# A change to a kernel

A Trainium2 kernel in Tile. Each change is traced through the code before it is run; then its result is given, and at the end why.

## The inputs

From the reference program:

~~~python
D_MODEL = 1024
BATCH = 1
SEQ = 512
DEPTH = 1
CHUNK = 64
N_MEM = 256
EPS = 1e-6
NEG_INF = -1e30
N_NORMS = 6
BRANCH_DIM = D_MODEL // 2
N_BRANCH = 3
HEAD_DIM = 64
A_Q_HEADS = BRANCH_DIM // HEAD_DIM
A_KV_HEADS = 2
A_GROUP = A_Q_HEADS // A_KV_HEADS
A_Q_DIM = A_Q_HEADS * HEAD_DIM
A_KV_DIM = A_KV_HEADS * HEAD_DIM
WINDOW = 128
WINDOW_CHUNKS = WINDOW // CHUNK
ATT_BLOCK = 128
SGU_CHUNK = 128
SGU_GROUPS = 4
SGU_DIM = BRANCH_DIM
SGU_GROUP_DIM = SGU_DIM // SGU_GROUPS
POOL_WINDOWS = (2, 4, 8, 16)
POOL_GROUPS = 4
POOL_DIM = BRANCH_DIM
POOL_GROUP_DIM = POOL_DIM // POOL_GROUPS
IN_SIZES = (A_Q_DIM, A_KV_DIM, A_KV_DIM, SGU_DIM, SGU_DIM, POOL_DIM, N_BRANCH * D_MODEL)
IN_DIM = A_Q_DIM + 2 * A_KV_DIM + 2 * SGU_DIM + POOL_DIM + N_BRANCH * D_MODEL
MEM_HEADS = 4
MEM_HEAD_DIM = 128
MEM_DIM = MEM_HEADS * MEM_HEAD_DIM
D_FF = 4 * D_MODEL
MLA_HEADS = 8
MLA_Q_RANK = 384
MLA_KV_RANK = 256
MLA_NOPE_DIM = 64
MLA_ROPE_DIM = 32
MLA_V_DIM = 64
FOX_HEADS = 8
def setup_inputs(seed=0):
    out = dict(first_inputs(seed))
    for name, value in second_inputs(seed + 1).items():
        if name != "x":
            out[name + "_2"] = value
    return out
def setup_inputs(seed=0):
    import zlib
    import numpy as np
    out = dict(_drawn_inputs(seed))
    spreads = {}
    factors = {'attn_sinks': 8.0,
     'b_ada_2': 8.0,
     'norm1_g_2': 8.0,
     'mla_qa_g_2': 8.0,
     'mla_kva_g_2': 8.0,
     'w_uq_2': 4.902,
     'mla_q_g_2': 8.0,
     'mla_k_g_2': 8.0,
     'fox_q_g_2': 8.0,
     'fox_k_g_2': 8.0,
     'b_f_2': 4.184,
     'norm2_g_2': 8.0}
    for name, (base, spread) in spreads.items():
        noise = np.random.default_rng([zlib.crc32(name.encode()), seed]).standard_normal(out[name].shape)
        drawn = base * np.exp(spread * noise) if base else spread * noise
        out[name] = __import__('jax').numpy.asarray(drawn.astype(out[name].dtype))
    for name, factor in factors.items():
        out[name] = (out[name] * factor).astype(out[name].dtype)
    return out
~~~

## The kernel

This version passes the check below. Parts that the changes do not touch are left out, as marked.

~~~python
import math
from contextlib import ExitStack
import numpy as np
import concourse.bass as bass
import concourse.tile as tile
from concourse import mybir
from concourse._compat import with_exitstack
import concourse._compat as _compat
def _warn_once_fixed(msg, *args, **kwargs):
    kwargs.pop("level", None)
    pass
_compat.warn_once_per_call_stack = _warn_once_fixed
_compat.log.warn_once_per_call_stack = _warn_once_fixed
try:
    import concourse.bass as _b
    _b.log.warn_once_per_call_stack = _warn_once_fixed
except Exception:
    pass
FT = mybir.dt.float32
FR = mybir.dt.float32r
BF = mybir.dt.bfloat16
F16 = mybir.dt.float16
I32 = mybir.dt.int32
U32 = mybir.dt.uint32
AF = mybir.ActivationFunctionType
OP = mybir.AluOpType
AX = mybir.AxisListType
PSUM = bass.MemoryType.PSUM
DRAM = bass.MemoryType.DRAM
S = 512
D = 1024
KT = 8
EPS = 1e-6
NEG = -1e30
P_LAYOUT = [
# ... lines 36 to 44 left out
P_N = _n
C_LAYOUT = [
# ... lines 47 to 54 left out
C_N = _n
# ... lines 56 to 58 left out
    def put(name, a):
        a = np.asarray(a, f)
        c[:, C_COL[name]:C_COL[name] + a.shape[1]] = a
# ... lines 62 to 80 left out
def pack_fm(w, tiles):
    k = w.shape[0] // 128
    cols = np.concatenate(tiles)
    a = w[:, cols].reshape(k, 128, len(tiles), 128)
    return np.ascontiguousarray(a.transpose(2, 1, 0, 3))
def rng_tiles(lo, hi):
    return [np.arange(i, i + 128) for i in range(lo, hi, 128)]
def col(v):
    return np.asarray(v).reshape(-1, 128).T
def lay_out(i):
    f = np.float32
    a = {}
    fm = lambda t: np.ascontiguousarray(t.reshape(t.shape[0], KT, 128).transpose(2, 1, 0))
    a["xT"] = fm(i["x"][0])
    a["memT"] = fm(i["mem"][0])
# ... lines 96 to 144 left out
    def put(name, b):
        b = np.asarray(b)
        b = b.reshape(128, -1)
        p[:, P_COL[name]:P_COL[name] + b.shape[1]] = b
# ... lines 149 to 161 left out
    gq, gk = i["mla_q_g_2"], i["mla_k_g_2"]
    z = lambda n: np.zeros(n, f)
    o = lambda n: np.ones(n, f)
    sw = lambda g: np.concatenate([g[80:96], g[64:80]])
    put("qa_e", np.concatenate([gq[:64], gq[64:], z(32)]))
    put("qb_e", np.concatenate([z(96), sw(gq)]))
# ... lines 168 to 177 left out
def tile_kernel(ctx, tc, I, out):
    nc = tc.nc
    V, A, G, T = nc.vector, nc.scalar, nc.gpsimd, nc.tensor
    per = ctx.enter_context(tc.tile_pool(name="per", bufs=1))
    dram = ctx.enter_context(tc.tile_pool(name="dram", bufs=1, space=DRAM))
# ... lines 183 to 185 left out
    def open_psum(**bufs):
        st = ExitStack()
        pl.psum = st.enter_context(tc.tile_pool(name="psum", bufs=1, space=PSUM, reuse_waits="tile"))
        pl.banks = bufs
        return st
    def ps(name, tag, shape=(128, 512)):
        return pl.psum.tile(list(shape), FT, name=name, tag=tag, bufs=pl.banks[tag])
    x = per.tile([128, KT, S], FT, name="x")
    prm = per.tile([128, P_N], FT, name="prm")
    cst = per.tile([128, C_N], FT, name="cst")
    mhalf = per.tile([128, 64], FT, name="mhalf")
    inv_d = per.tile([128, 1], FT, name="inv_d")
    warm = per.tile([128, 1], FT, name="warm")
# ... lines 199 to 201 left out
    def P(name, j=0, n=1):
        return prm[:, P_COL[name] + j:P_COL[name] + j + n]
    def C(name, j=0, n=1):
        return cst[:, C_COL[name] + j:C_COL[name] + j + n]
    ident = C("ident", 0, 128)
    one = C("one")
    def g(name, dt=FT, shape=(128, 512)):
        return pl.g.tile(list(shape), dt, name=name, tag="g")
    def small(name, n, dt=FT):
        if n <= 8:
            return pl.sm.tile([128, n], dt, name=name, tag="s", bufs=40)
        return pl.sm.tile([128, n], dt, name=name, tag="sb", bufs=6)
    def split(h, l, src, scale=None, eng=None):
        if scale is None:
            A.activation(h, src, AF.Copy)
            (eng or V).tensor_tensor(l, src, h.bitcast(FT), op=OP.subtract)
        else:
            A.activation(h, src, AF.Copy, scale=scale)
            V.scalar_tensor_tensor(l, src, scale, h.bitcast(FT), op0=OP.mult, op1=OP.subtract)
# ... lines 221 to 223 left out
    def fetch(ap, n=1024, eng=None, later_=None):
        r = pl.w.tile([128, 1024], FT, name="wr", tag="wr", bufs=pl.nr)
        nc.sync.dma_start(r[:, :n], ap)
        h = pl.w.tile([128, 1024], FR, name="wh", tag="wh", bufs=pl.nh)
        l = pl.w.tile([128, 1024], FR, name="wl", tag="wl", bufs=pl.nh)
        if later_ is None:
            split(h[:, :n], l[:, :n], r[:, :n], eng=eng)
        else:
            A.activation(h[:, :n], r[:, :n], AF.Copy)
            later_.append(lambda e: e.tensor_tensor(l[:, :n], r[:, :n], h[:, :n].bitcast(FT), op=OP.subtract))
        count[0] += pl.fill
        if fillers and count[0] > .999:
            count[0] -= 1
            fillers.pop(0)()
        return h[:, :n], l[:, :n]
    events, clock = [], [0]
    def tick():
        clock[0] += 1
        while events and events[0][0] <= clock[0]:
            events.pop(0)[1]()
    def at_times(times, steps):
        events.extend([(clock[0] + after, f) for after, f in zip(times, steps)])
        events.sort(key=lambda e: e[0])
    def settle(done=None, c=None):
        while events and (done is None or c.start not in done):
            events.pop(0)[1]()
    def mm3(o, pairs, first=True, last=True):
        n = len(pairs)
        for j, ((wh, wl), (xh, xl)) in enumerate(pairs):
            T.matmul(o, wh, xh, start=first and j == 0, stop=False)
            T.matmul(o, wh, xl, start=False, stop=False)
            T.matmul(o, wl, xh, start=False, stop=last and j == n - 1)
            tick()
    def linear(w, X, tag="mm", eng=None):
        h, l = w if isinstance(w, tuple) else fetch(w, len(X) * 128, eng=eng)
        h = h.rearrange("p (k c) -> p k c", c=128)
        l = l.rearrange("p (k c) -> p k c", c=128)
        o = ps("acc", tag)
        mm3(o, [((h[:, j], l[:, j]), X[j]) for j in range(len(X))])
        return o
    def linear2(w, X):
        k = len(X)
        h, l = w if isinstance(w, tuple) else fetch(w, 2 * k * 128)
        h = h.rearrange("p (m k c) -> p m k c", m=2, k=k)
        l = l.rearrange("p (m k c) -> p m k c", m=2, k=k)
        for a in range(2):
            o = ps("acc", "mm")
            mm3(o, [((h[:, a, j], l[:, a, j]), X[j]) for j in range(k)])
            yield o
    def rsqrt_mean(dst, src, n, inv):
        v = small("vv", n)
        V.tensor_scalar(v, src, inv, EPS, op0=OP.mult, op1=OP.add)
        G.tensor_tensor(dst, v, mhalf[:, :n], op=OP.pow)
    def turned(o, src, rows=0):
        T.transpose(o, src, ident[rows:, rows:])
    def ss_turned(dst, o, sq, w):
        for t in range(sq.shape[-1] // 128):
            turned(o[:, t * 128:(t + 1) * 128], sq[:, t * 128:(t + 1) * 128])
        V.tensor_reduce(dst, o[:, :sq.shape[-1]].rearrange("p (c n) -> p c n", n=w), axis=AX.X, op=OP.add)
    def bcast(r, name, tag="tp", nt=4):
        o = ps(name, tag)
        for t in range(nt):
            turned(o[:, t * 128:(t + 1) * 128], r[:, t:t + 1].to_broadcast([128, 128]))
        return o
    def token_rstd(sq, nt=4, name="rs", tag="tp"):
        o = ps(name + "_p", tag)
        r = small(name, nt)
        for t in range(nt):
            for j, q in enumerate(sq):
                T.matmul(o[:, t:t + 1], q[:, t * 128:(t + 1) * 128], inv_d, start=j == 0, stop=j == len(sq) - 1)
        v = small("rs_", nt)
        V.tensor_scalar(v, o[:, :nt], EPS, None, op0=OP.add)
        G.tensor_tensor(r, v, mhalf[:, :nt], op=OP.pow)
        return r
    class SumSq:
        def __init__(self, width=512, tag="sq", last=KT):
            self.acc, self.width, self.tag, self.last, self.n, self.parts = None, width, tag, last, 0, []
        def add(self, src, eng=None):
            if self.width == 256:
                q = pl.bd.tile([128, 256], FT, name="sq", tag=self.tag, bufs=3)
            else:
                q = g("sq")
            A.activation(q, src, AF.Square)
            self.n += 1
            if self.acc is None:
                self.acc = q
                self.parts = [q]
            elif self.n == self.last:
                self.parts.append(q)
            else:
                (eng or G).tensor_tensor(self.acc, self.acc, q, op=OP.add)
    st1 = ExitStack()
    pl.sm = st1.enter_context(tc.tile_pool(name="small", bufs=1))
    pl.w = st1.enter_context(tc.tile_pool(name="weights", bufs=1))
    pl.nr, pl.nh = 3, 4
    stg1 = ExitStack()
    pl.bd = stg1.enter_context(tc.tile_pool(name="boundary", bufs=1))
    pl.g = stg1.enter_context(tc.tile_pool(name="generic", bufs=32))
    sta = ExitStack()
    adp = sta.enter_context(tc.tile_pool(name="ada", bufs=1))
    st_ps = open_psum(mm=4, sc=2, tp=2)
    ada = {}
    def ada_unit(c, k):
        def run():
            r = pl.w.tile([128, 1024], FT, name="wr", tag="wr", bufs=pl.nr)
            nc.sync.dma_start(r, I["w_ada"][k * 128:(k + 1) * 128, c * 1024:(c + 1) * 1024])
            if k == 0:
                ada[c] = adp.tile([128, 1024], FT, name="adaacc", tag="adaacc", bufs=1)
                V.tensor_scalar(ada[c], r, silc[:, 0:1], None, op0=OP.mult)
            else:
                V.scalar_tensor_tensor(ada[c], r, silc[:, k:k + 1], ada[c], op0=OP.mult, op1=OP.add)
            if k == KT - 1:
                v = small("ada_s", 8)
                for j in range(2):
                    ss_turned(v[:, 4 * j:4 * j + 4], ps("ada_p", "tp"), ada[c][:, j * 512:(j + 1) * 512], 128)
                V.tensor_tensor(mod[:, c * 8:(c + 1) * 8], v[:, :8], P("b_ada", c * 8, 8), op=OP.add)
        return run
    ALL = slice(0, 512)
    pl.tag2 = "tp"
    HALVES = (slice(0, 256), slice(256, 512))
    def run(rests):
        f = rests.pop(0)
        if f:
            f()
    class Gained:
        def __init__(self, j0):
            self.j0, self.X, self.R, self.ss, self.done = j0, [], None, {}, set()
        def square(self, k, c=ALL, eng=None):
            if k == 0:
                self.ss[c.start] = SumSq(c.stop - c.start, "sq2")
            self.ss[c.start].add(x[:, k, c], eng)
        def take(self, k, c=ALL, square=True):
            if len(self.X) == k:
                self.X.append((g("xh", FR), g("xl", FR)))
            h, l = self.X[k]
            gain = P("g_norm", self.j0 + k)
            A.activation(h[:, c], x[:, k, c], AF.Copy, scale=gain)
            if square:
                self.square(k, c)
            if k == KT - 1:
                self.done.add(c.start)
            def rest():
                V.scalar_tensor_tensor(l[:, c], x[:, k, c], gain, h[:, c].bitcast(FT), op0=OP.mult, op1=OP.subtract)
            return rest
        def sums(self, c=ALL):
            self.r = token_rstd(self.ss[c.start].parts, nt=(c.stop - c.start) // 128, name="nr", tag=pl.tag2)
        def finish(self, c=ALL):
            n = (c.stop - c.start) // 128
            rp = bcast(self.r, "nrb", nt=n, tag=pl.tag2)
            if self.R is None:
                self.R = g("R")
            V.tensor_copy(self.R[:, c], rp[:, :n * 128])
            return self.R
    class Collect:
        def __init__(self, j0, c=ALL):
            self.j0, self.c, self.n = j0, c, c.stop - c.start
            self.ys, self.ss = {}, SumSq(self.n)
        def take(self, m, o, keep):
            self.ss.add(o)
            A.activation(keep, o, AF.Copy, scale=P("g_norm", self.j0 + m))
            self.ys[m] = keep
        def sums(self):
            self.r = token_rstd(self.ss.parts, nt=self.n // 128, name="pr")
        def finish(self, then):
            rp = bcast(self.r, "prb", nt=self.n // 128)[:, :self.n]
            rests = []
            for k in range(KT):
                t = g("pt_")[:, :self.n]
                V.tensor_tensor(t, self.ys[k], rp, op=OP.mult)
                V.tensor_tensor(x[:, k, self.c], x[:, k, self.c], t, op=OP.add)
                rests.append(then(k, self.c))
                if len(rests) > (self.n == 256):
                    run(rests)
            while rests:
                run(rests)
    def there_and_back(w, first=()):
        held = list(first)
        for m in range(KT):
            if m >= len(held):
                held.append(fetch(w[m]))
            yield HALVES[0], m, held[m]
        for m in range(KT - 1, -1, -1):
            yield HALVES[1], m, held[m] if m >= KT - 4 else fetch(w[m])
    def part(X, c):
        return [(h[:, c], l[:, c]) for h, l in X]
    def norms(times, y, n, c):
        def start(f, *a):
            return lambda: f(*a)
        steps = [start(n.sums, c), start(n.finish, c)]
        if y is not None:
            steps = [y.sums, start(y.finish, n.take)] + steps
        at_times(times, steps)
    def linears_halved(ws_, n):
        os_ = [ps("acc", "mm" if i < 4 else "sc") for i in range(len(ws_))]
        for c in HALVES:
            settle(n.done, c)
            for w, o in zip(ws_, os_):
                parts = [[p.rearrange("p (k c) -> p k c", c=128) for p in hl]
                         for hl in ([w] if isinstance(w, tuple) else w)]
                nk = KT // len(parts)
                mm3(o[:, c], [((parts[j // nk][0][:, j % nk], parts[j // nk][1][:, j % nk]), p)
                              for j, p in enumerate(part(n.X, c))])
        return os_
    n0 = Gained(0)
    w_first = [fetch(I["w_in"][10])]
    nc.sync.dma_start(x[:, 0], I["xT"][:, 0])
    nc.sync.dma_start(prm, I["params"])
    n0.take(0, square=False)()
    w_first.append(fetch(I["w_in"][11]))
    for k in range(1, KT):
        nc.sync.dma_start(x[:, k], I["xT"][:, k])
        n0.take(k, square=False)()
    w_first.append(fetch(I["w_in"][12]))
    nc.sync.dma_start(cst, I["consts"])
    for k in range(KT):
        n0.square(k, eng=V)
    w_first.append(fetch(I["w_in"][13]))
    X = n0.X
    identr = per.tile([128, 128], FR, name="identr")
    V.tensor_copy(identr, ident)
    identb = pl.bd.tile([128, 128], BF, name="identb")
    V.tensor_copy(identb, ident)
    maskw = pl.bd.tile([128, 256], BF, name="maskw")
    G.memset(maskw, 0.0)
    G.memset(maskw[0:64, 192:256], NEG)
    G.memset(maskw[64:128, 0:64], NEG)
    maskc = pl.bd.tile([128, 128], BF, name="maskc")
    io = pl.bd.tile([128, 128], FT, name="io")
    G.iota(io, pattern=[[1, 128]], base=0, channel_multiplier=-1, allow_small_or_imprecise_dtypes=True)
    V.tensor_scalar(maskc, io, 0.0, NEG, op0=OP.is_gt, op1=OP.mult)
    mod = per.tile([128, 48], FT, name="mod")
    silc = per.tile([128, 8], FT, name="silc")
# ... lines 456 to 460 left out
    first_p.append(linear(w_first[2], X))
    n0.sums()
    R = n0.finish()
    first_p.append(linear(w_first[3], X))
    st2 = ExitStack()
    br = st2.enter_context(tc.tile_pool(name="branches", bufs=1))
    def proj_in(m):
        return linear(I["w_in"][m], X)
    def branch_tiles():
        h = br.tile([128, 4, 512], FR, name="bh", tag="bh", bufs=2)
        l = br.tile([128, 4, 512], FR, name="bl", tag="bl", bufs=2)
        return h, l
# ... lines 473 to 480 left out
    def gelu_in(o):
        z = g("suz")
        V.tensor_tensor(z, o, R, op=OP.mult)
        A.activation(z, z, AF.Gelu_apprx_tanh)
        return z
# ... lines 486 to 488 left out
    for t in range(4):
# ... lines 490 to 492 left out
        z = g("vn")
        ss = small("ss", 1)
        A.activation(z, o, AF.Square, accum_out=ss)
        r = small("rsv", 1)
        rsqrt_mean(r, ss, 1, 1.0 / 512)
        V.scalar_tensor_tensor(z, o, r, gs, op0=OP.mult, op1=OP.mult)
        vn.append(z)
# ... lines 500 to 507 left out
        V.tensor_tensor(z, z, u[c], op=OP.mult)
# ... lines 509 to 511 left out
    V.tensor_scalar(silc, silc, 0.5, None, op0=OP.mult)
# ... lines 513 to 519 left out
        V.tensor_tensor(d, o, R, op=OP.mult)
# ... lines 521 to 524 left out
    V.tensor_tensor(vf, o, R, op=OP.mult)
# ... lines 526 to 532 left out
    def win_scores(n):
        c0 = 128 if n == 0 else 0
        soft[n, 0], soft[n, 1] = [], []
        for pr in range(2):
            ss = [ps("s", "sc").rearrange("p (a k) -> p a k", a=2) for _ in range(2)]
            for a in range(2):
                j = 2 * pr + a
                for kv, s in enumerate(ss):
                    rows = slice(kv * 64, kv * 64 + 64)
                    T.matmul(s[:, a, c0:], q[j][rows, n * 128:(n + 1) * 128],
                             kk[rows, (n - 1) * 128 + c0:(n + 1) * 128], start=a == 0, stop=False, skip_group_check=True)
            for s in ss:
                T.matmul(s[:, :, c0:], identb, maskw[:, None, c0:].to_broadcast([128, 2, 256 - c0]),
                         start=False, stop=True, skip_group_check=True)
            for kv, s in enumerate(ss):
                win_soft(n, kv, pr, s, c0)
    def win_soft(n, kv, pr, s, c0):
# ... lines 550 to 553 left out
        V.scalar_tensor_tensor(nm, mx, 0.125, sk, op0=OP.mult, op1=OP.max)
        V.tensor_scalar(nm, nm, -1.0, None, op0=OP.mult)
        se = small("se", 2)
        V.tensor_tensor(se, sk, nm, op=OP.add)
# ... lines 558 to 563 left out
        V.tensor_tensor(sm, sm, se, op=OP.add)
# ... lines 565 to 593 left out
    NG = 8
# ... lines 595 to 597 left out
    def gate(j):
        if j >= len(order):
            return
        n, m = order[j]
        o = proj_in(18 + n * 8 + m)
        t = br.tile([128, 512], FT, name="gate", tag="gate", bufs=NG)
        V.tensor_tensor(t, o, R, op=OP.mult)
        A.activation(t, t, AF.Tanh, scale=0.5)
        gate_of[n, m] = t
# ... lines 607 to 617 left out
                    V.scalar_tensor_tensor(gt, gt, 1.0, o, op0=OP.add, op1=OP.mult)
                    (V if i == 2 and m == KT - 1 else G).tensor_tensor(merged[m], merged[m], gt, op=OP.add)
                gate(i * 8 + m + NG)
    for j in range(NG):
        gate(j)
    project(0, 1)
    wp = g("wp").rearrange("p (g d) -> p g d", g=4)
    nc.sync.dma_start(wp, I["w_pool"])
    yh, yl = branch[2] = branch_tiles()
    for gi, w in enumerate((2, 4, 8, 16)):
        o = proj_in(14 + gi)
        c = br.tile([128, 528], FT, name="pc", tag="pc", bufs=2)
        G.memset(c[:, :16], 0.0)
        V.tensor_tensor(c[:, 16:], o, R, op=OP.mult)
        a = c
        step, lo = 1, 0
        while step < w:
            lo += step
            b = br.tile([128, 528], FT, name="pb", tag="pb", bufs=2)
            V.tensor_tensor(b[:, lo:], a[:, lo:], a[:, lo - step:528 - step], op=OP.add)
            a = b
            step *= 2
        d = g("pd")
        V.scalar_tensor_tensor(d, a[:, 16:], 1.0 / w, c[:, 16:], op0=OP.mult, op1=OP.subtract)
        f = small("pf", 16)
        V.tensor_tensor(f, a[:, 16:32], C("poolinv", gi * 16, 16), op=OP.mult)
        V.tensor_tensor(d[:, :16], f, c[:, 16:32], op=OP.subtract)
        o = ps("po", "sc")
        T.matmul(o, wp[:, gi], d, start=True, stop=True)
        split(yh[:, gi], yl[:, gi], o, P("pool_scale", gi))
    project(1, 0)
    project(2, 2)
    M = []
    for m in range(KT):
        h, l = g("mh", FR), g("ml", FR)
        split(h, l, merged[m], 0.5)
        M.append((h, l))
    y1 = Collect(8)
    ws_ = [fetch(I["w_out"][m]) for m in range(3)]
    os_ = [ps("acc", "mm") for _ in ws_]
    for ks in (range(KT - 2), range(KT - 2, KT)):
        for (h, l), o in zip(ws_, os_):
            h = h.rearrange("p (k c) -> p k c", c=128)
            l = l.rearrange("p (k c) -> p k c", c=128)
            mm3(o, [((h[:, k], l[:, k]), M[k]) for k in ks], ks[0] == 0, ks[-1] == KT - 1)
    for m in range(KT):
        y1.take(m, os_[m] if m < len(os_) else linear(I["w_out"][m], M), g("y"))
    st2.close()
    st2 = ExitStack()
    mp_ = st2.enter_context(tc.tile_pool(name="mem", bufs=1, reuse_waits="tile"))
    mem = mp_.tile([128, KT, 256], FT, name="mem")
    nc.sync.dma_start(mem, I["memT"])
    MX = []
    mh = mp_.tile([128, KT, 256], FR, name="mh_")
    ml = mp_.tile([128, KT, 256], FR, name="ml_")
    mss = SumSq(256)
    for k in range(KT):
        split(mh[:, k], ml[:, k], mem[:, k], P("g_mem", k))
        MX.append((mh[:, k], ml[:, k]))
        mss.add(mem[:, k])
    Rm = mp_.tile([128, 256], FT, name="Rm")
    rms = []
    def mem_norm():
        rms.append(token_rstd(mss.parts, nt=2, name="nmr"))
        rm_p = bcast(rms[0], "nmb", nt=2)
        V.tensor_copy(Rm, rm_p[:, :256])
    mk = mp_.tile([128, 4, 256], FT, name="mk")
    mv = mp_.tile([128, 2, 512], FT, name="mv")
    n2 = Gained(16)
    at_times((3, 5, 10, 50, 55), [mem_norm, y1.sums, lambda: y1.finish(n2.take), n2.sums, n2.finish])
    pl.fill = 0
    for m in range(4):
        h, l = fetch(I["w_k_mem"][m])
        h = h.rearrange("p (k c) -> p k c", c=128)
        l = l.rearrange("p (k c) -> p k c", c=128)
        o = ps("acc", "mm")
        mm3(o[:, :256], [((h[:, j], l[:, j]), MX[j]) for j in range(KT)])
        V.tensor_tensor(mk[:, m], o[:, :256], Rm, op=OP.mult)
    ov = [ps("acc", "mm"), ps("acc", "mm")]
    for kp in range(4):
        h, l = fetch(I["w_v_mem"][kp], eng=G if kp == 1 else None)
        h = h.rearrange("p (k c) -> p k c", c=512)
        l = l.rearrange("p (k c) -> p k c", c=512)
        for t in range(2):
            tk = slice(t * 128, (t + 1) * 128)
            for a in range(2):
                k = 2 * kp + a
                T.matmul(ov[t], mh[:, k, tk], h[:, a], start=k == 0, stop=False)
                T.matmul(ov[t], ml[:, k, tk], h[:, a], start=False, stop=False)
                T.matmul(ov[t], mh[:, k, tk], l[:, a], start=False, stop=k == KT - 1)
                tick()
    for t in range(2):
        A.activation(mv[:, t], ov[t], AF.Copy, scale=rms[0][:, t:t + 1])
    settle(n2.done, ALL)
    X = n2.X
    sc_m = 1.0 / math.sqrt(128)
    OM = []
    qms, pms = {}, {}
    def mem_query(hd):
        o = linear(I["w_q_mem"][hd], X)
        qms[hd] = g("qm")
        settle()
        V.tensor_tensor(qms[hd], o, n2.R, op=OP.mult)
    def mem_scores(hd):
        p = pms[hd] = mp_.tile([128, 4, 256], FT, name="pm", tag="pm", bufs=2)
        for tp in range(2):
            sm = small("smm", 2)
            nm = small("nmm", 2)
            s = ps("sm_", "sc").rearrange("p (a k) -> p a k", a=2)
            for a in range(2):
                t = 2 * tp + a
                T.matmul(s[:, a], qms[hd][:, t * 128:(t + 1) * 128], mk[:, hd], start=True, stop=True)
            V.reduce_max(nm, s, axis=AX.X)
            V.tensor_scalar(nm, nm, -sc_m, None, op0=OP.mult)
            for a in range(2):
                t = 2 * tp + a
                A.activation(p[:, t], s[:, a], AF.Exp, bias=nm[:, a:a + 1], scale=sc_m, accum_out=sm[:, a:a + 1])
            V.reciprocal(sm, sm)
            for a in range(2):
                t = 2 * tp + a
                V.tensor_scalar(p[:, t], p[:, t], sm[:, a:a + 1], None, op0=OP.mult)
    def mem_values(hd):
        p = pms[hd]
        pts = []
        for kb in range(2):
            pp = ps("ptm", "tp")
            for t in range(4):
                turned(pp[:, t * 128:(t + 1) * 128], p[:, t, kb * 128:(kb + 1) * 128])
            pt = g("ptm")
            if kb == 0:
                V.tensor_copy(pt, pp)
            else:
                A.activation(pt, pp, AF.Copy)
            pts.append(pt)
        o = ps("om", "tp")
        for kb in range(2):
            T.matmul(o, mv[:, kb, hd * 128:(hd + 1) * 128], pts[kb], start=kb == 0, stop=kb == 1)
        h, l = g("omh", FR), g("oml", FR)
        split(h, l, o)
# ... lines 757 to 770 left out
    for c in HALVES:
        y3 = Collect(24, c)
        m = 0
        for mp in range(4):
# ... lines 775 to 777 left out
            for a in range(2):
                o = ps("acc", "mm")
                mm3(o[:, c], [((h[:, a, j], l[:, a, j]), p) for j, p in enumerate(part(OM, c))])
                y3.take(m, o[:, c], ys[m][:, c])
                m += 1
        if c.start:
# ... lines 784 to 787 left out
    X, R = n4.X, n4.R
# ... lines 789 to 791 left out
    tab = st3.enter_context(tc.tile_pool(name="tables", bufs=1, reuse_waits="tile", side="right"))
    st2 = ExitStack()
    ff = st2.enter_context(tc.tile_pool(name="ffn", bufs=1, reuse_waits="tile"))
    yacc = ff.tile([128, KT, 512], FT, name="yacc")
    MAGIC = 12582912.0
# ... lines 797 to 799 left out
        V.tensor_scalar(ang, posf, invf, None, op0=OP.mult)
        kq = g("kq")
        V.tensor_scalar(kq, ang, 1.0 / (2.0 * math.pi), MAGIC, op0=OP.mult, op1=OP.add)
        V.tensor_scalar(kq, kq, MAGIC, None, op0=OP.subtract)
# ... lines 804 to 815 left out
    def table(sn, cs, a, b, sgn, more, name):
        bc = small("bc", 1)
        V.tensor_tensor(bc, b, sgn, op=OP.mult)
        ac = a
        if more is not None:
            ac = small("ac", 1)
            V.tensor_tensor(ac, a, more, op=OP.mult)
        t = tab.tile([128, 512], FT, name=name, tag=name)
        V.tensor_scalar(t, cs, ac, None, op0=OP.mult)
        V.scalar_tensor_tensor(t, sn, bc, t, op0=OP.mult, op1=OP.add)
        tabs[name] = t
    def rotary_tables():
        posi = g("posi", I32)
        nc.sync.dma_start(posi, bass.AP(tensor=I["pos"].tensor, offset=I["pos"].offset, ap=[[0, 128], [1, 512]]))
        posf = g("posf")
        V.tensor_copy(posf, posi)
        sn, cs = trig(posf, C("invf_e"))
        table(sn, cs, P("qa_e"), P("qb_e"), C("sgn_e"), P("ka_e"), "tq_e")
        sn, cs = trig(posf, C("invf_o"))
        table(sn, cs, P("qa_o"), P("qb_o"), C("sgn_o"), P("ka_o"), "tq_o")
        table(sn, cs, P("kpa"), P("kpb"), C("sgn_o"), None, "tk")
    pl.fill = 1
    for gr in range(4):
        U = []
        for m in range(8):
# ... lines 841 to 845 left out
            h = ff.tile([128, 512], FR, name="uh", tag="uh", bufs=10)
            l = ff.tile([128, 512], FR, name="ul", tag="ul", bufs=10)
# ... lines 848 to 869 left out
    class Modulated:
        def __init__(self, gname, sh, scl):
            self.g1 = small("g1", 8)
            self.sh = sh
            V.scalar_tensor_tensor(self.g1, mod[:, scl * 8:scl * 8 + 8], 1.0, P(gname, 0, 8), op0=OP.add, op1=OP.mult)
            self.X, self.ss, self.done = [], {}, set()
        def take(self, k, c=ALL):
            if c.start not in self.ss:
                self.ss[c.start] = SumSq(c.stop - c.start, "sq2")
            self.ss[c.start].add(x[:, k, c])
        def sums(self, c=ALL):
            self.r = token_rstd(self.ss[c.start].parts, nt=(c.stop - c.start) // 128, name="mr", tag=pl.tag2)
        def finish(self, c=ALL):
            n = c.stop - c.start
            rp = bcast(self.r, "mrb", nt=n // 128, tag=pl.tag2)[:, :n]
            rests = []
            for k in range(KT):
                if len(self.X) == k:
                    self.X.append(pl.X())
                t = pl.bd.tile([128, 256], FT, name="mt", tag="mt", bufs=3)
                shift = mod[:, self.sh * 8 + k:self.sh * 8 + k + 1]
                h, l = self.X[k]
                V.scalar_tensor_tensor(t, x[:, k, c], self.g1[:, k:k + 1], rp, op0=OP.mult, op1=OP.mult)
                A.activation(h[:, c], t, AF.Identity, bias=shift)
                rests.append(lambda t=t, l=l, h=h, shift=shift: V.scalar_tensor_tensor(
                    l[:, c], t, shift, h[:, c].bitcast(FT), op0=OP.add, op1=OP.subtract))
                if len(rests) > 1:
                    run(rests)
            while rests:
                run(rests)
            self.done.add(c.start)
    def fetch_u(ap):
        r = pl.w.tile([128, 1024], FT, name="wr", tag="wr", bufs=pl.nr)
        nc.sync.dma_start(r, ap)
        parts = []
        for c in (slice(0, 512), slice(512, 1024)):
            h, l = (ff.tile([128, 512], FR, name=n, tag=n, bufs=10) for n in ("uh", "ul"))
            split(h, l, r[:, c])
            parts.append((h, l))
        return parts
    pl.X = lambda: (g("xh", FR), g("xl", FR))
    m1 = Modulated("norm1", 0, 1)
    for c, m, (h, l) in there_and_back(I["w_down"][24:]):
# ... lines 913 to 918 left out
        V.tensor_tensor(yacc[:, m, c], o[:, c], yacc[:, m, c], op=OP.add)
        y5.take(m, yacc[:, m, c], yacc[:, m, c])
        if m == 7 - c.start // 256 * 7:
            if c.start:
# ... lines 923 to 927 left out
    X = m1.X
# ... lines 929 to 931 left out
    at = st2.enter_context(tc.tile_pool(name="attn", bufs=1, reuse_waits="tile"))
    x1 = dram.tile([128, KT, S], FT, name="x1")
    nc.sync.dma_start(x1, x)
    fq, fk = [x[:, m] for m in range(4)], [x[:, 4 + m] for m in range(4)]
    rf = at.tile([128, 64], FT, name="rf", tag="rf")
    vfox = at.tile([128, 4, 512], FT, name="vfox")
    sums = []
    def fox_sums():
        m, s = sums.pop(0)
        fp_ = ps("fss", "tp")
        v = small("fss_", 8)
        ss_turned(v, fp_, s, 64)
        rsqrt_mean(rf[:, m * 8:m * 8 + 8], v, 8, 1.0 / 64)
    def fox_in(m, w=None):
        o = linear(w or I["w_in2"][6 + m], X)
        if sums:
            fox_sums()
        if m < 8:
            V.tensor_copy(x[:, m], o)
            s = g("fqks")
            A.activation(s, o, AF.Square)
            sums.append((m, s))
            return
        zz = g("fv")
# ... lines 956 to 961 left out
    class LowRank:
        def __init__(self, gname, dim, name):
            self.gname, self.dim, self.name, self.parts, self.ss = gname, dim, name, [], SumSq(last=0)
        def take(self, o):
            h, l = g(self.name + "h", FR), g(self.name + "l", FR)
            split(h, l, o, P(self.gname, len(self.parts)))
            self.ss.add(o)
            self.parts.append((h, l))
        def finish(self):
            r = at.tile([128, 4], FT, name=self.name + "r", tag=self.name + "r")
            o = ps("lr_p", "tp")
            v = small("lr_", 4)
            ss_turned(v, o, self.ss.acc, 128)
            rsqrt_mean(r, v, 4, 1.0 / self.dim)
            return r
    ckv, cq = LowRank("kva_g", 256, "ckv"), LowRank("qa_g", 384, "cq")
    for o in first_p[:2]:
        ckv.take(o)
    for o in first_p[2:]:
        cq.take(o)
    CKV, CQ = ckv.parts, cq.parts
    rckv = ckv.finish()
    o = linear(I["w_in2"][5], X)
    misc = g("misc")
# ... lines 986 to 993 left out
    fox_in(0)
    rcq = cq.finish()
    sskpe_p = ps("sskpe", "tp")
    sskpe = small("sskpe", 4)
# ... lines 998 to 1000 left out
    krot = at.tile([128, 512], FT, name="krot")
# ... lines 1002 to 1006 left out
    for m in range(4):
        o = ps("acc", "mm")
        mm3(o, [((h[:, m, k], l[:, m, k]), CKV[k]) for k in range(2)])
        zz = at.tile([128, 512], FT, name="kn", tag="kn", bufs=4)
        V.tensor_tensor(zz, o, Rckv, op=OP.mult)
# ... lines 1012 to 1018 left out
    vmla = at.tile([128, 4, 512], FT, name="vmla")
# ... lines 1020 to 1028 left out
    rk = at.tile([128, 32], FT, name="rk", tag="rk")
    rsqrt_mean(rk, ks, 32, 1.0 / 96)
    fc = at.tile([8, 512], FT, name="fc", tag="fc")
    nfc = at.tile([8, 512], FT, name="nfc", tag="nfc")
# ... lines 1033 to 1044 left out
        V.tensor_scalar(d, e, 2.0, None, op0=OP.add)
        V.reciprocal(d, d)
        V.tensor_tensor(e, e, d, op=OP.mult)
        V.tensor_tensor(d, e, e, op=OP.mult)
# ... lines 1049 to 1051 left out
        V.scalar_tensor_tensor(pz, pz, 1.0, e, op0=OP.add, op1=OP.mult)
        V.tensor_scalar(z, z, 0.0, None, op0=OP.min)
        V.scalar_tensor_tensor(z, pz, -2.0, z, op0=OP.mult, op1=OP.add)
        return z, tri
    def forget_sums(z, tri):
        cp = ps("fc_p", "tp")
        for t in range(4):
            T.matmul(cp[:8, t * 128:], z[:, t * 8:(t + 1) * 8], tri[:, :512 - t * 128],
                     start=t == 0, stop=t == 3, skip_group_check=True)
        A.activation(fc, cp[:8], AF.Copy)
        A.activation(nfc, cp[:8], AF.Copy, scale=-1.0)
# ... lines 1063 to 1066 left out
    SEG = [0, 128, 384, 768]
    PSEG = [0, 512, 896, 1152]
    ATT = {}
    def start_head(i):
        p = at.tile([128, 1280], FT, name="ap", tag="ap", bufs=AP)
        if i % 2 == 0:
            sums_[i // 2] = small("asm", 8).rearrange("p (t a) -> p t a", a=2)
        ATT[i] = (p, small("anm", 4), sums_[i // 2])
# ... lines 1075 to 1088 left out
    def turn_keys(i, n_):
        p = ATT[i][0]
        if i not in PT:
            PT[i] = at.tile([128, 1280], FT, name="apt", tag="apt", bufs=2)
# ... lines 1093 to 1104 left out
    def scale_out(j):
        r = sums_.pop(j)
        V.reciprocal(r, r)
        RS[j] = at.tile([128, 512], FT, name="ox", tag="ox", bufs=1)
        A.activation(RS[j].rearrange("p (t a c) -> p t a c", t=4, a=2),
                     r[:, :, :, None].to_broadcast([128, 4, 2, 64]), AF.Copy)
    def values(j):
# ... lines 1112 to 1116 left out
        rb = at.tile([128, 512], FT, name="ob", tag="ob", bufs=2)
# ... lines 1118 to 1125 left out
        def rest():
            V.tensor_tensor(rb, o, rb, op=OP.mult)
            O[j] = g("oh", FR), g("ol", FR)
            split(*O[j], rb)
# ... lines 1130 to 1132 left out
    AP = 3
# ... lines 1134 to 1136 left out
    RX = {}
    def fox_scale(i):
        j = (i - 8) // 2
        for k, c0 in enumerate((j * 8, 32 + j * 8)):
            RX[i, k] = g("rx")
            A.activation(RX[i, k].rearrange("p (t c) -> p t c", c=64),
                         rf[:, c0:c0 + 8, None].to_broadcast([128, 8, 64]), AF.Copy)
    def fox_norm(zt, rx, parts_):
        o = ps("fb_p", "tp")
        for t in range(4):
            turned(o[:, t * 128:(t + 1) * 128], rx[:, t * 128:(t + 1) * 128])
        for y, r, gain in parts_:
            if gain is None:
                V.tensor_tensor(y[r], zt[r], o[r], op=OP.mult)
            else:
                V.scalar_tensor_tensor(y[r], zt[r], gain[r], o[r], op0=OP.mult, op1=OP.mult)
    def queries_load(j):
        h, l = fetch(I["w_uq"][j], 768)
        wuq[j] = (h.rearrange("p (m k c) -> p m k c", m=2, k=3), l.rearrange("p (m k c) -> p m k c", m=2, k=3))
# ... lines 1156 to 1193 left out
        V.tensor_tensor(v, v, rcq, op=OP.mult)
        V.tensor_tensor(v, v, rcq, op=OP.mult)
        rq = small("rq", 4)
        rsqrt_mean(rq, v, 4, 1.0 / 96)
        def rest():
            kh = g("kh")
            lo, hi = slice(0, 64), slice(64, 128)
            nr, rr = (hi, lo) if a else (lo, hi)
            V.tensor_tensor(kh[nr], kn[j][nr], kb_p[nr], op=OP.mult)
            V.tensor_tensor(kh[rr], krot[rr], kb_p[rr], op=OP.mult)
            V.scalar_tensor_tensor(rq, rq, 96.0 ** -0.5, rcq, op0=OP.mult, op1=OP.mult)
            Q[i] = (qh, kh, rq)
# ... lines 1206 to 1220 left out
    O = {}
# ... lines 1222 to 1236 left out
    for k in range(16):
# ... lines 1238 to 1240 left out
        if k:
            turn_keys(last, 0)
            turn_keys(last, 1)
        head_scores(seq[k], (lambda: turn_keys(last, 2)) if k else (lambda: None))
        while later:
            later.pop()()
# ... lines 1247 to 1257 left out
        if nxt is not None:
            prepare2(nxt)
        if sums:
            fox_sums()
        for m in {13: (0, 1, 2, 4, 5, 6), 15: (3, 7)}.get(k, ()):
# ... lines 1263 to 1275 left out
    O = [O[j] for j in range(8)]
# ... lines 1277 to 1279 left out
    hx = hs.enter_context(tc.tile_pool(name="h2", bufs=1, reuse_waits="tile", side="right"))
    pl.X = lambda: (hx.tile([128, 512], FR, name="hh", tag="hh", bufs=8),
                    hx.tile([128, 512], FR, name="hl", tag="hl", bufs=8))
    pl.tag2 = "tp"
    m2 = Modulated("norm2", 3, 4)
    for c, m, (h, l) in there_and_back(I["w_o"], w_next):
# ... lines 1286 to 1289 left out
        V.scalar_tensor_tensor(x[:, m, c], o[:, c], mod[:, 16 + m:17 + m], x[:, m, c], op0=OP.mult, op1=OP.add)
        m2.take(m, c)
        if m == 7 - c.start // 256 * 7:
            if c.start:
# ... lines 1294 to 1297 left out
    X = m2.X
    stg1.close()
    st_ps.close()
    NT, ND = 128, 384
    DENSE = slice(NT, 512)
    stg1 = ExitStack()
    pl.g = stg1.enter_context(tc.tile_pool(name="generic2", bufs=4, reuse_waits="tile"))
    sp = stg1.enter_context(tc.tile_pool(name="sparse", bufs=1, reuse_waits="tile"))
    st_ps = open_psum(mm=3, sc=3, tp=2)
    XD = part(X, DENSE)
    SP0, SPN, BUD, ST, CUT = 24, 32, 3.05, 3, 69
    THREE = range(2, 32, 3)
    AHEAD = [e for e in range(4, 128) if e % 4 < 2 or (e % 4 == 2 and e // 4 in THREE)]
    ROWS = {False: (1, 1, 1, 1, 1, 1, 1, 1), True: (1, 1, 0, 1, 1, 1, 0, 1)}
    FIRST = AHEAD + [0, 1, 2, 3, 6]
    NB = len(AHEAD)
    xd = dram.tile([128, 4, D], FT, name="xd")
    Gd = dram.tile([32, 128, 12, 4, 32], FT, name="Gd")
    stash = dram.tile([NB, 128, ND], FT, name="stash")
    def up(w, dst):
        h, l = w
        h = h.rearrange("p (k c) -> p k c", c=128)
        l = l.rearrange("p (k c) -> p k c", c=128)
        o = ps("acc", "mm")[:, :ND]
        mm3(o, [((h[:, j], l[:, j]), XD[j]) for j in range(KT)])
        A.activation(dst, o, AF.Gelu_apprx_tanh)
    def ua():
        return pl.g.tile([128, ND], FT, name="ua", tag="ua")
    st2 = ExitStack()
    rt = st2.enter_context(tc.tile_pool(name="route", bufs=1, reuse_waits="tile"))
    st4 = ExitStack()
    rs = st4.enter_context(tc.tile_pool(name="scores", bufs=1, reuse_waits="tile", side="right"))
    iota = C("iota", 0, 128)
    iota2 = rt.tile([128, 128, 2], F16, name="iota2")
    V.tensor_copy(iota2, iota[:, :, None].to_broadcast([128, 128, 2]))
    iotar = rt.tile([128, 16, 16], BF, name="iotar")
    V.tensor_copy(iotar, iota[:, :16, None].to_broadcast([128, 16, 16]))
    BIGN = -3.0e38
    v16s = [rt.tile([128, 16, 16], FT, name="v16", tag="v16", bufs=4) for _ in range(4)]
    i16s = [rt.tile([128, 16, 16], U32, name="i16", tag="i16", bufs=4) for _ in range(4)]
    for b in range(4):
        QP = []
        for m in range(b * 4, b * 4 + 4):
            o = first_p[m] if m < 3 else linear(I["w_pq"][m], X, eng=G if m > 4 else None)
            z = rs.tile([128, 512], FT, name="qp", tag="qp", bufs=8)
            A.activation(z, o, AF.Copy)
            QP.append(z)
        skT = rs.tile([128, 4, 128], FT, name="skT", tag="skT", bufs=2)
        nc.sync.dma_start(skT, I["skT"][:, b * 4:b * 4 + 4])
        for tt in range(4):
            v16, i16 = v16s[tt], i16s[tt]
            o = ps("scp", "sc")
            sc = rs.tile([128, 4, 128], FT, name="scr", tag="scr", bufs=2)
# ... lines 1351 to 1361 left out
    for tt in range(4):
        for q4 in range(2):
# ... lines 1364 to 1366 left out
            z = pl.g.tile([128, 512], FT, name="ua", tag="ua")
            A.activation(z, o, AF.Copy)
            nc.sync.dma_start(xd[:, tt, q4 * 512:(q4 + 1) * 512], z)
    g2d = dram.tile([128, D], FT, name="g2d")
    for q4 in range(2):
# ... lines 1372 to 1375 left out
        z = pl.g.tile([128, 512], FT, name="ua", tag="ua")
        A.activation(z, o, AF.Copy)
        nc.sync.dma_start(g2d[:, q4 * 512:(q4 + 1) * 512], z)
    htok = sp.tile([128, 1024], FT, name="htok")
# ... lines 1380 to 1387 left out
    urow, vrow = (sp.tile([128, 128], I32, name=n) for n in ("urow", "vrow"))
    sgate, sdot = (sp.tile([128, 128], FT, name=n) for n in ("sgate", "sdot"))
    ysp = sp.tile([128, 1024], FT, name="ysp")
    v_rows = I["peer_v"].rearrange("a b d -> (a b) d")
    def row_of(table, rows, k):
        r = sp.tile([128, 1024], FT, name="row", tag="row", bufs=NROW)
        G.indirect_dma_start(out=r, out_offset=None, in_=table,
                             in_offset=bass.IndirectOffsetOnAxis(ap=rows[:, k:k + 1], axis=0))
        return r
    def sparse_dot(k, r):
        V.scalar_tensor_tensor(r, r, 1.0, htok, op0=OP.mult, op1=OP.mult, accum_out=sdot[:, k:k + 1])
        if k % 16 == 15:
            c = sdot[:, k - 15:k + 1]
            A.activation(c, c, AF.Gelu_apprx_tanh)
    def sparse_weight(h):
        c = slice(h * 16, h * 16 + 16)
        V.tensor_tensor(sgate[:, c], sgate[:, c], sdot[:, c], op=OP.mult)
    def sparse_add(k, r):
        if k == 0:
            V.tensor_scalar(ysp, r, sgate[:, 0:1], None, op0=OP.mult)
        else:
            V.scalar_tensor_tensor(ysp, r, sgate[:, k:k + 1], ysp, op0=OP.mult, op1=OP.add)
    NROW, LAG = 4, 3
# ... lines 1411 to 1430 left out
    rg = st4.enter_context(tc.tile_pool(name="gates", bufs=1, reuse_waits="tile", side="right"))
    after_up = []
    ETs, GGs, stgs = {}, {}, {}
    def small3(name, dt=FT):
        return rt.tile([128, 128], dt, name=name, tag=name, bufs=1)
    TOPK = 1.5
    def route(tt):
        v16, i16 = v16s[tt], i16s[tt]
        ib = rt.tile([128, 16, 16], BF, name="ib", tag="ib", bufs=1)
# ... lines 1440 to 1442 left out
        cand = rt.tile([128, 8, 80], FT, name="cand", tag="cand", bufs=1)
# ... lines 1444 to 1449 left out
        ts_ = rt.tile([128, 8, 16], FT, name="ts_", tag="ts_", bufs=1)
        pi = rt.tile([128, 8, 16], U32, name="pi", tag="pi", bufs=1)
# ... lines 1452 to 1470 left out
        V.tensor_scalar(fl, pf, 0.125, 1.4375, op0=OP.mult, op1=OP.subtract)
        V.tensor_scalar(fl, fl, MAGIC, MAGIC, op0=OP.add, op1=OP.subtract)
        V.tensor_scalar(w8, pf, 72.0, 0.0, op0=OP.subtract, op1=OP.max)
        V.scalar_tensor_tensor(ii, fl, 0.0, w8, op0=OP.max, op1=OP.add)
        V.scalar_tensor_tensor(jj, fl, -8.0, pf, op0=OP.mult, op1=OP.add)
        V.scalar_tensor_tensor(jj, jj, 8.0, w8, op0=OP.subtract, op1=OP.subtract)
        V.tensor_scalar(fl, pf, 8.0, 8.0, op0=OP.is_ge, op1=OP.mult)
        V.tensor_tensor(jj, jj, fl, op=OP.add)
        V.tensor_scalar(fl, pf, 16.0, 8.0, op0=OP.is_ge, op1=OP.mult)
        V.tensor_tensor(jj, jj, fl, op=OP.subtract)
        yield 2.0
        iv = ib.rearrange("p (h s) k -> p h s k", s=2)
        E = []
        for side, rank in ((0, ii), (1, jj)):
# ... lines 1485 to 1487 left out
            oh = rt.tile([128, 8, 16, 16], BF, name="oh", tag="oh", bufs=1)
            V.tensor_tensor(oh, rb.rearrange("p (h k) -> p h k", k=16)[:, :, None, :].to_broadcast([128, 8, 16, 16]),
                            iotar[:, None].to_broadcast([128, 8, 16, 16]), op=OP.is_equal)
            w = rt.tile([128, 8, 16, 16], BF, name="wide", tag="wide", bufs=1)
# ... lines 1492 to 1501 left out
        V.reduce_sum(sm, exv, axis=AX.X)
# ... lines 1503 to 1511 left out
        et = rt.tile([128, 64, 2, 2], F16, name="et", tag="et", bufs=2)
        gsc = rt.tile([128, 128], FT, name="gsc", tag="gsc", bufs=2)
        def turn():
            tp_ = ps("rt_p", "sc")
            for j, src in enumerate((E[0], E[1], ex)):
                turned(tp_[:, j * 128:(j + 1) * 128], src)
            A.activation(et, tp_[:, :256].rearrange("p (a g t) -> p g a t", a=2, t=2), AF.Copy)
            A.activation(gsc, tp_[:, 256:384], AF.Copy, scale=16384.0)
        after_up.append(turn)
        yield 0
        gg = rt.tile([128, 64, 2, 2], F16, name="gg", tag="gg", bufs=2)
# ... lines 1523 to 1528 left out
    def by_token(v, g):
        return v[:, g:g + 4].rearrange("p g a t -> p (g a) t")[:, :, None, :].to_broadcast(B8)
    def gate_set(tt, bl, t8):
        g = bl * 16 + t8 * 4
        o1, o2 = (rg.tile(B8, F16, name=n, tag=n, bufs=2) for n in ("oh1", "oh2"))
# ... lines 1534 to 1537 left out
        def products():
            if t8 == 0:
                stgs[0] = rg.tile([128, 128, 32], FT, name="stg", tag="stg", bufs=2)
# ... lines 1541 to 1611 left out
    ex_ = st2.enter_context(tc.tile_pool(name="experts", bufs=1, reuse_waits="tile"))
    g2b = ex_.tile([128, D], FT, name="g2b")
    nc.sync.dma_start(g2b, g2d)
    rows_out = out.rearrange("(t p) d -> p t d", p=128)
    def back(tt):
        return x[:, 2 * tt:2 * tt + 2].rearrange("p a c -> p (a c)")
    def leave(tt, c, y):
        z = pl.g.tile([128, 512], FT, name="ua", tag="ua")
        xr = back(tt)[:, c]
        V.tensor_tensor(z, y, g2b[:, c], op=OP.mult)
        V.tensor_tensor(xr, xr, z, op=OP.add)
        nc.sync.dma_start(rows_out[:, tt, c], xr)
    def sparse_out():
        for half in range(2):
            c = slice(half * 512, half * 512 + 512)
            leave(0, c, ysp[:, c])
    Gs, Ws, VVs, ups = {}, {}, {}, {}
    def gates_load(gr):
        Gs[gr] = ex_.tile([128, 12, 4, 32], FT, name="Gt", tag="Gt", bufs=2)
        nc.sync.dma_start(Gs[gr], Gd[gr])
        for j in range(4):
            if gr * 4 + j in AHEAD:
                As[gr, j] = ua()
                nc.sync.dma_start(As[gr, j], stash[AHEAD.index(gr * 4 + j)])
    def up_load(gr, j):
        if gr * 4 + j in AHEAD:
            return
        ups[gr, j] = fetch(I["peer_u"][gr * 4 + j], eng=V)
    def up_now(gr, j):
        As[gr, j] = ua()
        up(ups.pop((gr, j)), As[gr, j])
    pend = []
    def weigh(gr, j):
        a = As.pop((gr, j))
        V.tensor_tensor(a.rearrange("p (b t) -> p b t", t=32), a.rearrange("p (b t) -> p b t", t=32),
                        Gs[gr][:, :, j], op=OP.mult)
        h = ex_.tile([128, ND], FR, name="ah", tag="ah", bufs=8)
        l = ex_.tile([128, ND], FR, name="al", tag="al", bufs=8)
        A.activation(h, a, AF.Copy)
        pend.append(lambda: V.tensor_tensor(l, a, h.bitcast(FT), op=OP.subtract))
        Ws[gr, j] = (h, l)
    def rest():
        while pend:
            pend.pop(0)()
    def down_load(n, eng=None):
        r = back(n % 4)
        nc.sync.dma_start(r, I["peer_v"][n])
        h = ex_.tile([128, 1024], FR, name="vh", tag="vh", bufs=4)
        l = ex_.tile([128, 1024], FR, name="vl", tag="vl", bufs=4)
        split(h, l, r, eng=eng)
        VVs[n] = (h, l)
    def down(n, todo_):
        vh, vl = VVs[n]
        wh, wl = Ws[n // 4, n % 4]
        for k, (w, v) in enumerate(((wh, vh), (wl, vh), (wh, vl))):
            for tt, half in todo_:
                T.matmul(kept[tt, half], w[:, tt * 128:(tt + 1) * 128], v[:, half * 512:half * 512 + 512],
                         start=n == 0 and k == 0, stop=n == 127 and k == 2, skip_group_check=True)
    UP, UPL, WEIGH = {1: 2, 4: 3}, {1: 2, 5: 3}, {1: 0, 3: 1, 5: 2, 7: 3}
# ... lines 1671 to 1721 left out
def kernel(**inputs):
# ... lines 1723 to 1728 left out
    I = {n[3:-5]: nc.dram_tensor(n, a.shape, _mybir.dt.from_np(a.dtype), kind="ExternalInput").ap()
         for n, a in arrays.items()}
    out = nc.dram_tensor("out_0_dram", (S, D), FT, kind="ExternalOutput").ap()
# ... lines 1732 to 1737 left out
~~~

## The check

Each version is built for the chip and then run in the instruction-level simulator with its race detector on. The run must end, and the outputs must be finite and agree with the reference within bounds. A version can fail by a data race, a semaphore race, a deadlock, NaN or inf, wrong values, a read of memory that it has not written, or a refusal by the build. The simulator fills memory that was never written with NaN and refuses most reads of bytes that still belong to an earlier tile. Tile gives a tile its slot at its first write; tiles of one tag take their slots in the order in which the code first writes them, while other ready work may be reordered; a deadlock over slots is found when the kernel is built. The race detector takes semaphore waits and drains, with what follows from them, as order. Queue order serves between TensorE's matmuls and transposes, except in the row-tile case below; on another engine it does not order a compute instruction's write after an earlier compute instruction's read, whatever the distance. It also counts as data races, when nothing orders them, two engines on one PSUM bank and 32-partition quadrant, reads included; two matmuls from different row tiles of one tiling mode into one bank and quadrant; and two Pool instructions in which different Q7 cores both read or both write the same 16 partitions, the cores being counted from each operand's start partition. A wait on an engine's compute instruction covers its earlier compute instructions. Most reads of SBUF or PSUM bytes last written under another tensor's name are refused, padding included.

## Change 1, to the kernel above

~~~diff
--- before.py
+++ after.py
@@ -379,7 +379,7 @@
             self.j0, self.c, self.n = j0, c, c.stop - c.start
             self.ys, self.ss = {}, SumSq(self.n)
         def take(self, m, o, keep):
-            self.ss.add(o)
+            self.ss.add(o, V if self.n == 256 else G)
             A.activation(keep, o, AF.Copy, scale=P("g_norm", self.j0 + m))
             self.ys[m] = keep
         def sums(self):
@@ -684,7 +684,7 @@
     mk = mp_.tile([128, 4, 256], FT, name="mk")
     mv = mp_.tile([128, 2, 512], FT, name="mv")
     n2 = Gained(16)
-    at_times((3, 5, 10, 50, 55), [mem_norm, y1.sums, lambda: y1.finish(n2.take), n2.sums, n2.finish])
+    at_times((3, 7, 12, 46, 50), [y1.sums, lambda: y1.finish(n2.take), mem_norm, n2.sums, n2.finish])
     pl.fill = 0
     for m in range(4):
         h, l = fetch(I["w_k_mem"][m])
~~~

### Trace

1. The diff, in order.
   - Hunk 1: `Collect.take` passes an engine to `SumSq.add`: `V` when `self.n == 256`, else `G`. It touches the running sum `self.acc` and the squares `q` (tag "sq", 3 slots in `pl.bd` at width 256, or tag "g" at width 512).
   - Hunk 2: the event list before the memory keys changes from times (3, 5, 10, 50, 55) with `mem_norm` first to (3, 7, 12, 46, 50) with `y1.sums`, `y1.finish`, `mem_norm`, `n2.sums`, `n2.finish`. It touches `Rm`, `rms`, the "tp" PSUM tiles, `x` and the n2 tiles.

2. Hunk 1, engine and operands. The altered line is `(eng or G).tensor_tensor(self.acc, self.acc, q, op=OP.add)`. Both inputs are full 128-partition SBUF tiles of FT, so they start in the same quadrant. The PSUM operand `o` is read only by `A.activation(q, src, AF.Square)`. At width 512 the engine remains GpSimd, as `eng or G` gave before. At width 256 it becomes VectorE, which the Trainium skill recommends for elementwise work over GpSimd. The operands are legal.

3. Hunk 1, slots. Can the three "sq" slots run out? For `y3`, k=0 makes `acc` (slot 1), n=2 to 7 alternate over the other slots and are released after their add, and n=8 is kept in `parts`. At most acc, the last part and one more are live. The new adds on VectorE wait for ScalarE squares already issued and for earlier VectorE adds to `acc`, and those squares wait for earlier VectorE adds to free slots. That runs forward in program order, so no cycle appears from these lines.

4. Hunk 2, ticks by hand. `tick()` is called once per pair in `mm3` and once per `a` in the `w_v_mem` loop. Let the clock at `at_times` be B, so events stand at B+3, B+7, B+12, B+46 and B+50. For m=0, `fetch` does not tick; a filler such as `ada_unit` calls `ss_turned`, which does not tick either. Then `mm3(o[:, :256], ...)` has 8 pairs, so the clock goes from B to B+8.
   - B+3: `y1.sums` runs `token_rstd`, using direct `T.matmul` calls without a tick.
   - B+7: `y1.finish(n2.take)` runs `bcast`, the VectorE adds and `n2.take`, again without a tick.
   - B+8: `mm3` returns.

5. What comes next in the code at B+8? The next line is `V.tensor_tensor(mk[:, m], o[:, :256], Rm, op=OP.mult)` with m=0. Who has written `Rm` by then? `Rm = mp_.tile([128, 256], FT, name="Rm")` only names the tile. The sole printed writer is `V.tensor_copy(Rm, rm_p[:, :256])` inside `mem_norm`, which now stands at B+12. In the old list it stood at B+3, before the first use.

6. Could something run the event sooner? `settle` is the other place that pops events, and its first call after `at_times` is `settle(n2.done, ALL)`, after the value loop. Inside the m loop nothing printed calls it. For m=1 the clock runs from B+9 to B+16, so `mem_norm` is traced at B+12, after the m=0 multiply. For m=1, 2 and 3 `Rm` is written first; only m=0 reads it too early.

7. Can Tile's ordering repair that? Tile takes dependencies from the order in which code traces accesses. The m=0 read comes before the write, so at most a write-after-read edge follows, keeping the write behind the read. `Rm` gets its slot only at its first write, so the read names a tile with no written bytes. In the simulator such bytes are NaN or belong to an earlier tile.

8. The remaining events. The key loop makes 32 ticks and the value loop 16, in all 48. `n2.sums` at B+46 falls in kp=3 and needs `n2.ss[0]`, filled at B+7. `n2.finish` at B+50 falls in the first `mem_query` linear, before `settle()` and the use of `n2.R`. `rms[0]` is first read after the value loop, well past B+12. These places hold.

9. Weighing. Hunk 1 shows no fault. Hunk 2 makes the first key multiply read `Rm` before its only writer, on every schedule. The expected failure is a read of a tile never written, met either when the tile is accessed without contents or when the simulator reads those bytes; NaN downstream in `mk` would be the later symptom.

Verdict before the run: it reads memory that it has not written, or goes out of bounds (chance of passing: 2 in 100).

### Result

The version read memory that it had not written, or went out of bounds.

~~~text
RuntimeError: Attempt to read data for sbuf tensor Rm_3117 (id: 494) accessed memory that's potentially conflicting with
  - bl_783 (line 471, id: 134)
~~~

## Trying a fix

Step 5 finds it: `Rm_3117` (id 494) is `Rm`, read for m=0 before `mem_norm` writes it. Its bytes still belong to `bl_783` (id 134), the "bl" tile that line 471 makes in `branch_tiles`. `mem_norm` must be traced by tick 8; the new order can stay.

~~~diff
--- before.py
+++ after.py
@@ -685,5 +685,5 @@
     mv = mp_.tile([128, 2, 512], FT, name="mv")
     n2 = Gained(16)
-    at_times((3, 7, 12, 46, 50), [y1.sums, lambda: y1.finish(n2.take), mem_norm, n2.sums, n2.finish])
+    at_times((3, 7, 8, 46, 50), [y1.sums, lambda: y1.finish(n2.take), mem_norm, n2.sums, n2.finish])
     pl.fill = 0
     for m in range(4):
~~~

The eighth tick of the first key product fires `mem_norm` inside `mm3`, before the multiply that reads `Rm`. Its two "tp" tiles follow the two of `y1`, whose uses need nothing from `mem_norm`, so two slots suffice. No tile is added. The margin is zero ticks but the count is fixed. The remaining risk is a fault hidden so far, such as slot order around the VectorE sums in left-out lines. Chance of passing: 88 in 100.

The patched version passed the check.

The run confirms that `mem_norm` at time 8 comes before the first read of `Rm`; the patched version was not run on a chip. The patch cures the fault: the eighth tick fires the copy inside the first `mm3`. It keeps the new order and both `y1` times, and gives up only the four-tick delay. A time below 8 would leave a margin. The VectorE sums passed along with it.

## Why change 1 failed

Tile derives dependencies from the order in which the code makes accesses. A read that the code issues before the only writer therefore never waits for that writer. The rule comes from the code and from Tile's tracking; the message gives the outcome. Before the change, time 3 placed `mem_norm` inside the first `mm3`, ahead of all four multiplies.

A chip would be harmed too (not run): the code orders the multiply before the normalisation factors exist, so `mk[:, 0]` would be scaled by whatever bytes lie there, and those keys feed `mem_scores`.

The trace in hindsight. The verdict before the run was right. Steps 4 and 5 decided it.

Three side remarks are false as written, though none bears on the fault. Step 2 calls the `(eng or G).tensor_tensor(...)` line altered, while the diff alters only the `self.ss.add(o)` call; it also says that `o` is read only by the square, while `A.activation(keep, o, AF.Copy, ...)` in `Collect.take` reads it too. Step 8 says that `rms[0]` is first read after the value loop, while `bcast(rms[0], "nmb", nt=2)` reads it inside `mem_norm`, just after it is made. The counts of step 8 hold. Recounted: 4 × 8 = 32 key ticks and 4 × 2 × 2 = 16 value ticks give 48; tick 46 lies in kp=3; tick 50 lies in the first `mem_query`.

Step 7 left open whether NaN or an earlier tile's bytes would be met; the message settles it as bytes of `bl`. The patched version keeps the `Collect.take` engine choice, so step 3's question about the "sq" slots is settled for the check.

To carry over. When events fired by a tick counter are retimed, count the ticks up to the first reader of each tile that an event writes, and confirm that the writer's time falls no later than that count, or that a `settle` traced before the reader fires the event.
